# A change to a kernel

A Trainium2 kernel in Tile. Each change is traced through the code before it is run; then its result is given, and at the end why.

## The inputs

From the reference program:

~~~python
D_MODEL = 1024
BATCH = 1
SEQ = 1024
DEPTH = 2
N_A = max(1, DEPTH // 2)
N_B = DEPTH - N_A
D_RNN = 1280
RNN_BLOCKS = 10
RNN_BW = D_RNN // RNN_BLOCKS
CONV_WIDTH = 4
LRU_C = 8.0
N_HEADS = 8
QK_NOPE = 128
QK_ROPE = 64
V_DIM = 128
KV_RANK = 256
Q_RANK = 384
ROPE_THETA = 10000.0
Q_BLOCK = 128
ATTN_SCALE = (QK_NOPE + QK_ROPE) ** -0.5
EPS = 1e-6
kernel_name = "yoco_rglru_mla_hybrid"
_drawn_inputs = setup_inputs
def setup_inputs(seed: int = 0) -> dict:
    key = jax.random.key(seed)
    ks = jax.random.split(key, 24)
    f32 = jnp.float32
    nrm = lambda k, shape, fan_in: jax.random.normal(k, shape, f32) * (fan_in ** -0.5)
    gain = lambda k, shape: 1.0 + 0.02 * jax.random.normal(k, shape, f32)
    small = lambda k, shape: 0.01 * jax.random.normal(k, shape, f32)
    u = jax.random.uniform(ks[8], (N_A, D_RNN), f32, 0.9, 0.999)
    a0 = u ** (1.0 / LRU_C)
    lam = jnp.log(a0) - jnp.log1p(-a0)
    return {
        "x": jax.random.normal(ks[0], (BATCH, SEQ, D_MODEL), f32),
        "norm_a": gain(ks[1], (N_A, D_MODEL)),
        "w_in_a": nrm(ks[2], (N_A, D_MODEL, 2 * D_RNN), D_MODEL),
        "conv_w": nrm(ks[3], (N_A, CONV_WIDTH, D_RNN), CONV_WIDTH),
        "conv_b": small(ks[4], (N_A, D_RNN)),
        "w_rg": nrm(ks[5], (N_A, RNN_BLOCKS, RNN_BW, RNN_BW), RNN_BW),
        "b_rg": small(ks[6], (N_A, D_RNN)),
        "w_ig": nrm(ks[7], (N_A, RNN_BLOCKS, RNN_BW, RNN_BW), RNN_BW),
        "b_ig": small(ks[9], (N_A, D_RNN)),
        "lru_lambda": lam,
        "w_out_a": nrm(ks[10], (N_A, D_RNN, D_MODEL), D_RNN),
        "norm_kv": gain(ks[11], (D_MODEL,)),
        "w_dkv": nrm(ks[12], (D_MODEL, KV_RANK + QK_ROPE), D_MODEL),
        "kv_norm": gain(ks[13], (KV_RANK,)),
        "w_uk": nrm(ks[14], (KV_RANK, N_HEADS, QK_NOPE), KV_RANK),
        "w_uv": nrm(ks[15], (KV_RANK, N_HEADS, V_DIM), KV_RANK),
        "norm_b": gain(ks[16], (N_B, D_MODEL)),
        "w_in_b": nrm(ks[17], (N_B, D_MODEL, Q_RANK + N_HEADS * V_DIM), D_MODEL),
        "q_norm": gain(ks[18], (N_B, Q_RANK)),
        "w_uq": nrm(ks[19], (N_B, Q_RANK, N_HEADS, QK_NOPE + QK_ROPE), Q_RANK),
        "w_out_b": nrm(ks[20], (N_B, N_HEADS * V_DIM, D_MODEL), N_HEADS * V_DIM),
        "final_norm": gain(ks[21], (D_MODEL,)),
    }
def setup_inputs(seed=0):
    import zlib
    import numpy as np
    out = dict(_drawn_inputs(seed))
    spreads = {}
    factors = {'norm_a': 5.453,
     'b_rg': 8.0,
     'b_ig': 8.0,
     'norm_kv': 8.0,
     'kv_norm': 8.0,
     'norm_b': 8.0,
     'q_norm': 8.0,
     'final_norm': 2.748}
    for name, (base, spread) in spreads.items():
        noise = np.random.default_rng([zlib.crc32(name.encode()), seed]).standard_normal(out[name].shape)
        drawn = base * np.exp(spread * noise) if base else spread * noise
        out[name] = __import__('jax').numpy.asarray(drawn.astype(out[name].dtype))
    for name, factor in factors.items():
        out[name] = (out[name] * factor).astype(out[name].dtype)
    return out
~~~

## The kernel

This version passes the check below.

~~~python
from contextlib import ExitStack
import numpy as np
import concourse.bass as bass
import concourse.tile as tile
from concourse import mybir
from concourse.masks import make_identity
F32 = mybir.dt.float32
F32R = mybir.dt.float32r
AF = mybir.ActivationFunctionType
ALU = mybir.AluOpType
AX = mybir.AxisListType
PSUM = bass.MemoryType.PSUM
DRAM = bass.MemoryType.DRAM
S = 1024
D = 1024
NKT = 8
NCT = 10
NH = 8
EPS = 1e-6
SCALE = 192 ** -0.5
NEG = -1e30
P = 128
NPAGES = 36
NSPILL = 6
WPRI = 100
GSIG = 0
WOUT_AT = (0, 2, 4)
DPART = ((0, 0, 2), (0, 2, 4), (0, 4, 6), (1, 0, 2), (1, 2, 4), (1, 4, 6))
PEORD = 0
TLS = 0
DEPQ = "gpsimd"
LOOK = 2
KQ_AT = (0, 1, 1, 1, 0, 1, 0, 0)
V0_AT = (1, 1, 1, 1, 0)
V_AT = (0, 0, 0, 0, 0, 0, 1, 1)
D_AT = (0, 1, 1, 1, 1, 1, 1, 1)
PVD = 1
VQB = 4
TF = 2
HW = 512
_E = mybir.EngineType
SPN = (14, 5)
PG1 = 1
CHUNKS = ((0, 512), (512, 256), (768, 256))
FINAL = ((0, 2, "vector", "sync"), (6, 8, "gpsimd", "scalar"), (2, 4, "vector", "sync"), (4, 6, "vector", "sync"))
GADD = (1, 3)
MAN0 = "SAD"
NA, CW, CB, BR, BI, LAM, NKV, KVN, NB, QN, FN, NVEC = 0, 8, 48, 58, 68, 78, 88, 96, 98, 106, 109, 117
def trunk(tc, xT, wina, vecs, wgate, wouta, winc, wuk, wuv, wuq, wuqr, woutb, rope, outT, dbg=None):
    nc = tc.nc
    V, A, T, G = nc.vector, nc.scalar, nc.tensor, nc.gpsimd
    dbg = dbg or {}
    DQ = getattr(nc, DEPQ)
    es = ExitStack()
    if PEORD:
        es.enter_context(tc.manual_schedule(engines={mybir.EngineType.PE}))
    con = es.enter_context(tc.tile_pool(name="con", bufs=1))
    pgs = es.enter_context(tc.tile_pool(name="pgs", bufs=NPAGES))
    wp = es.enter_context(tc.tile_pool(name="wp", bufs=4))
    dp = es.enter_context(tc.tile_pool(name="dp", bufs=1, space=DRAM))
    uid = [0]
    def nm(s):
        uid[0] += 1
        return f"{s}_{uid[0]}"
    def page(dt=F32R):
        return pgs.tile([P, S], dt, tag="pg", name=nm("pg"))
    def f(ap):
        return ap.bitcast(F32)
    def hl(src, hi, lo):
        A.activation(out=hi, in_=src, func=AF.Copy)
        V.tensor_tensor(out=lo, in0=src, in1=f(hi), op=ALU.subtract)
    def wload(src, n, gain=None, tag="w", pool=wp, rb=2, hb=4, pri=True, cast=False):
        with tc.high_priority(offset=WPRI if pri else 0):
            raw = pool.tile([P, n], F32, tag=tag + "r", bufs=rb, name=nm("wr"))
            hi = pool.tile([P, n], F32R, tag=tag + "h", bufs=hb, name=nm("wh"))
            lo = pool.tile([P, n], F32R, tag=tag + "l", bufs=hb, name=nm("wl"))
            nc.sync.dma_start(out=raw, in_=src)
            if gain is not None:
                k = n // P
                r3 = raw.rearrange("p (k m) -> p k m", m=P)
                V.tensor_tensor(out=r3, in0=r3, in1=gain.unsqueeze(2).to_broadcast([P, k, P]), op=ALU.mult)
            if cast:
                G.dma_start(out=hi, in_=src)
                V.tensor_tensor(out=lo, in0=raw, in1=f(hi), op=ALU.subtract)
            else:
                hl(raw, hi, lo)
        return hi, lo
    def wtile(src, nk, gain=None, step=4, cast=False):
        ks = []
        for k0 in range(0, nk, step):
            k1 = min(nk, k0 + step)
            hi, lo = wload(src[:, k0 * P:k1 * P], (k1 - k0) * P, None if gain is None else gain[:, k0:k1], cast=cast)
            for k in range(k1 - k0):
                ks.append((hi[:, k * P:(k + 1) * P], lo[:, k * P:(k + 1) * P]))
        return ks
    def mm3(ps, w, r, first, last):
        T.matmul(out=ps, lhsT=w[0], rhs=r[0], start=first, stop=False)
        T.matmul(out=ps, lhsT=w[0], rhs=r[1], start=False, stop=False)
        T.matmul(out=ps, lhsT=w[1], rhs=r[0], start=False, stop=last)
    def mmt(ps, ws, rs, sl, first=True, last=True):
        n = len(ws)
        for k in range(n):
            mm3(ps, ws[k], (rs[k][0][:, sl], rs[k][1][:, sl]), first and k == 0, last and k == n - 1)
    def hs(h):
        return slice(h * HW, (h + 1) * HW)
    vec = con.tile([P, NVEC], F32, name="vec")
    nc.sync.dma_start(out=vec, in_=vecs)
    tiny = con.tile([P, 1], F32, name="tiny")
    V.memset(tiny, 1e-30)
    atab = con.tile([P, 1], F32, name="atab")
    onesd = con.tile([P, P], F32, name="onesd")
    V.memset(onesd, 1.0)
    onesr = con.tile([P, P], F32R, name="onesr")
    V.tensor_copy(out=onesr, in_=onesd)
    def rstd(acc_half, out, ps, inv, y, u, parts=None):
        if parts is None:
            T.matmul(out=ps, lhsT=onesd, rhs=acc_half, start=True, stop=True)
        else:
            hl(acc_half, *parts)
            T.matmul(out=ps, lhsT=onesr, rhs=parts[0], start=True, stop=False)
            T.matmul(out=ps, lhsT=onesr, rhs=parts[1], start=False, stop=True)
        newton(out, ps, inv, y, u)
    def newton(out, ps, inv, y, u):
        A.activation(out=y, in_=ps, func=AF.Abs_reciprocal_sqrt, scale=inv)
        V.tensor_tensor(out=u, in0=y, in1=y, op=ALU.mult)
        V.scalar_tensor_tensor(out=u, in0=ps, scalar=inv, in1=u, op0=ALU.mult, op1=ALU.mult)
        V.scalar_tensor_tensor(out=out, in0=u, scalar=-3.0, in1=y, op0=ALU.add, op1=ALU.mult)
    def sumsq(acc, sq, first, n):
        if first:
            V.scalar_tensor_tensor(out=acc, in0=acc, scalar=EPS * n / P, in1=sq, op0=ALU.add, op1=ALU.add)
        else:
            V.tensor_tensor(out=acc, in0=acc, in1=sq, op=ALU.add)
    def byr(out, src, r):
        V.scalar_tensor_tensor(out=out, in0=src, scalar=-0.5, in1=r, op0=ALU.mult, op1=ALU.mult)
    ident = con.tile([P, P], F32, name="ident")
    make_identity(nc, ident)
    mask = con.tile([P, P], F32, name="mask")
    G.memset(mask, 0.0)
    G.affine_select(out=mask, in_=mask, compare_op=ALU.is_ge, fill=NEG, base=0, pattern=[[-1, P]], channel_multiplier=1)
    pr_ = ExitStack()
    rbp = pr_.enter_context(tc.tile_pool(name="rbp", bufs=1))
    pa = ExitStack()
    ta = pa.enter_context(tc.tile_pool(name="ta", bufs=2))
    pp = ExitStack()
    psp = pp.enter_context(tc.tile_pool(name="psp", bufs=8, space=PSUM))
    def tt(dt=F32):
        return ta.tile([P, HW], dt, tag="t", bufs=14, name=nm("t"))
    def pst():
        return psp.tile([P, HW], F32, tag="ps", name=nm("ps"))
    spc = con.tile([P, 2, NCT], F32, name="spc")
    lam = vec[:, LAM:LAM + NCT]
    def softplus():
        tl_ = [con.tile([P, NCT], F32, name=f"sp{i}") for i in range(5)]
        ti = con.tile([P, NCT], mybir.dt.int32, name="spi")
        y, n, fr, p_, q = tl_
        V.tensor_scalar(out=y, in0=lam, scalar1=-1.0, scalar2=None, op0=ALU.mult)
        yield
        V.tensor_tensor(out=y, in0=y, in1=lam, op=ALU.min)
        yield
        V.tensor_scalar(out=y, in0=y, scalar1=-87.0, scalar2=None, op0=ALU.max)
        yield
        V.tensor_scalar(out=n, in0=y, scalar1=1.4426950408889634, scalar2=None, op0=ALU.mult)
        yield
        V.tensor_copy(out=ti, in_=n)
        yield
        V.tensor_copy(out=n, in_=ti)
        yield
        V.scalar_tensor_tensor(out=fr, in0=n, scalar=-0.693359375, in1=y, op0=ALU.mult, op1=ALU.add)
        yield
        V.scalar_tensor_tensor(out=fr, in0=n, scalar=2.12194440e-4, in1=fr, op0=ALU.mult, op1=ALU.add)
        yield
        c = 1.0
        cs = []
        for k in range(1, 13):
            c /= k
            cs.append(c)
        V.tensor_scalar(out=p_, in0=fr, scalar1=cs[-1], scalar2=None, op0=ALU.mult)
        yield
        for k in range(len(cs) - 2, -1, -1):
            V.scalar_tensor_tensor(out=p_, in0=p_, scalar=cs[k], in1=fr, op0=ALU.add, op1=ALU.mult)
            yield
        V.tensor_scalar(out=n, in0=n, scalar1=127.0, scalar2=8388608.0, op0=ALU.add, op1=ALU.mult)
        yield
        V.tensor_copy(out=ti, in_=n)
        yield
        V.scalar_tensor_tensor(out=y, in0=p_, scalar=1.0, in1=ti.bitcast(F32), op0=ALU.add, op1=ALU.mult)
        yield
        V.tensor_scalar(out=n, in0=y, scalar1=2.0, scalar2=None, op0=ALU.add)
        yield
        V.reciprocal(out=fr, in_=n)
        yield
        V.tensor_tensor(out=fr, in0=fr, in1=y, op=ALU.mult)
        yield
        V.tensor_tensor(out=q, in0=fr, in1=fr, op=ALU.mult)
        yield
        V.tensor_scalar(out=p_, in0=q, scalar1=1.0 / 19, scalar2=None, op0=ALU.mult)
        yield
        for k in (17, 15, 13, 11, 9, 7, 5, 3):
            V.scalar_tensor_tensor(out=p_, in0=p_, scalar=1.0 / k, in1=q, op0=ALU.add, op1=ALU.mult)
            yield
        V.scalar_tensor_tensor(out=p_, in0=p_, scalar=1.0, in1=fr, op0=ALU.add, op1=ALU.mult)
        yield
        V.tensor_scalar(out=n, in0=lam, scalar1=-1.0, scalar2=0.0, op0=ALU.mult, op1=ALU.max)
        yield
        V.scalar_tensor_tensor(out=n, in0=p_, scalar=2.0, in1=n, op0=ALU.mult, op1=ALU.add)
        yield
        for i, s in enumerate((-8.0, 8.0)):
            V.tensor_scalar(out=spc[:, i, :], in0=n, scalar1=s, scalar2=None, op0=ALU.mult)
            yield
    accp = rbp.tile([P, S], F32, tag="rb", bufs=1, name="accp")
    wx, wg, xs, xrs = [], [], [], []
    def xload(k):
        xr = page(F32)
        nc.sync.dma_start(out=xr, in_=xT[:, k, :])
        xrs.append(xr)
    def xsplit(k):
        g = vec[:, NA + k:NA + k + 1]
        xh, xl = page(), page()
        A.activation(out=xh, in_=xrs[k], func=AF.Copy, scale=g)
        V.scalar_tensor_tensor(out=xl, in0=xrs[k], scalar=g, in1=f(xh), op0=ALU.mult, op1=ALU.subtract)
        xs.append((xh, xl))
    def wraw(src, k0):
        raw = wp.tile([P, 4 * P], F32, tag="wr", bufs=2, name=nm("wr"))
        nc.sync.dma_start(out=raw, in_=src[:, k0 * P:(k0 + 4) * P])
        return raw
    def wsplit(raw, ks):
        hi = wp.tile([P, 4 * P], F32R, tag="wh", bufs=4, name=nm("wh"))
        lo = wp.tile([P, 4 * P], F32R, tag="wl", bufs=4, name=nm("wl"))
        hl(raw, hi, lo)
        ks += [(hi[:, k * P:(k + 1) * P], lo[:, k * P:(k + 1) * P]) for k in range(4)]
    def squares(k):
        if k == 0:
            A.activation(out=accp, in_=xrs[k], func=AF.Square)
        else:
            A.activation(out=xrs[k], in_=xrs[k], func=AF.Square)
            if k in GADD:
                G.tensor_tensor(out=accp, in0=accp, in1=xrs[k], op=ALU.add)
            else:
                sumsq(accp, xrs[k], k == 7, D)
    warm = pst()
    for i in range(14):
        T.matmul(out=warm[:, 0:P], lhsT=onesd, rhs=onesd, start=True, stop=True)
    rb = accp
    with tc.manual_schedule(engines={dict(S=_E.SP, A=_E.Activation, D=_E.DVE, P=_E.PE, G=_E.Pool)[c] for c in MAN0}):
        A.activation(out=atab, in_=onesd[:, 0:1], func=AF.Abs_reciprocal_sqrt)
        sp = softplus()
        def step(n):
            for _ in range(n):
                next(sp, None)
        xload(0)
        r = [wraw(wina[0], 0)]
        r.append(wraw(wina[NCT], 0))
        xload(1)
        xload(2)
        xload(3)
        step(SPN[0])
        xsplit(0)
        wsplit(r[0], wx)
        wsplit(r[1], wg)
        r = [wraw(wina[0], 4), wraw(wina[NCT], 4)]
        for k in range(4, NKT):
            xload(k)
        xsplit(1)
        step(SPN[1])
        squares(0)
        xsplit(2)
        step(SPN[1])
        squares(1)
        xsplit(3)
        step(SPN[1])
        wsplit(r[0], wx)
        wsplit(r[1], wg)
        step(SPN[1])
        for k in range(4, NKT):
            xsplit(k)
            step(SPN[1])
            squares(k - 2)
            step(SPN[1])
        ws = wload(wgate[0], 2 * P, tag="s", pool=ta, rb=1, hb=1)
        squares(6)
        squares(7)
        step(99)
        ps0 = [pst() for _ in range(4)]
        for k in range(NKT):
            for i in range(4):
                mm3(ps0[i], (wx, wg)[i // 2][k], (xs[k][0][:, hs(i % 2)], xs[k][1][:, hs(i % 2)]), k == 0, k == NKT - 1)
        for h in range(2):
            t1, t2 = tt(), tt()
            rstd(accp[:, hs(h)], rb[:, hs(h)], pst(), 1.0 / D, t1, t2)
    ys = []
    def conv(ct, ps):
        cwv = [vec[:, CW + NCT * j + ct:CW + NCT * j + ct + 1] for j in range(4)]
        cbv = vec[:, CB + ct:CB + ct + 1]
        xcs = []
        xb_prev = None
        for h in range(2):
            xb = ta.tile([P, 3 + HW], F32, tag="xb", name=nm("xb"))
            if h == 0:
                V.memset(xb[:, 0:3], 0.0)
            else:
                V.tensor_copy(out=xb[:, 0:3], in_=xb_prev[:, HW:HW + 3])
            byr(xb[:, 3:], ps[h], rb[:, hs(h)])
            xb_prev = xb
            xc = tt()
            A.activation(out=xc, in_=xb[:, 3:], func=AF.Identity, scale=cwv[3], bias=cbv)
            for j in (2, 1, 0):
                V.scalar_tensor_tensor(out=xc, in0=xb[:, j:j + HW], scalar=cwv[j], in1=xc, op0=ALU.mult, op1=ALU.add)
            xch = tt(F32R)
            xcl = tt(F32R)
            hl(xc, xch, xcl)
            xcs.append((xc, xch, xcl))
        return xcs
    def gates_a(ct, wg, pgs_):
        gt = page(F32)
        for h in range(2):
            if pgs_ is None:
                pg = pst()
                mmt(pg, wg, xs, hs(h))
            else:
                pg = pgs_[h]
            gf = gt[:, hs(h)]
            byr(gf, pg, rb[:, hs(h)])
            if GSIG:
                sg = tt()
                A.activation(out=sg, in_=gf, func=AF.Sigmoid)
                V.tensor_tensor(out=gf, in0=gf, in1=sg, op=ALU.mult)
            else:
                A.activation(out=gf, in_=gf, func=AF.Silu)
        return gt
    def rgig(ct, ws, xcs):
        rgh, rgl = ws
        st = []
        for h in range(2):
            xc, xch, xcl = xcs[h]
            pr, pi = pst(), pst()
            mm3(pr, (rgh[:, 0:P], rgl[:, 0:P]), (xch, xcl), True, True)
            mm3(pi, (rgh[:, P:], rgl[:, P:]), (xch, xcl), True, True)
            thr, thi = tt(), tt()
            A.activation(out=thr, in_=pr, func=AF.Sigmoid, bias=vec[:, BR + ct:BR + ct + 1])
            A.activation(out=thi, in_=pi, func=AF.Sigmoid, bias=vec[:, BI + ct:BI + ct + 1])
            V.tensor_tensor(out=xc, in0=xc, in1=thi, op=ALU.mult)
            st.append((xc, thr))
        return st
    def tail(ct, st, gt):
        av = []
        for h in range(2):
            xc, thr = st[h]
            th, a_ = tt(), tt()
            A.activation(out=th, in_=thr, func=AF.Tanh, scale=spc[:, 1, ct:ct + 1])
            A.activation(out=a_, in_=thr, func=AF.Exp, scale=spc[:, 0, ct:ct + 1])
            A.activation(out=thr, in_=a_, func=AF.Square)
            V.scalar_tensor_tensor(out=thr, in0=thr, scalar=1.0, in1=th, op0=ALU.add, op1=ALU.mult)
            av.append(a_)
        yh, yl = page(), page()
        for h in range(2):
            b_, thr = st[h]
            A.activation(out=thr, in_=thr, func=AF.Sqrt, bias=tiny)
            V.tensor_tensor(out=b_, in0=b_, in1=thr, op=ALU.mult)
            V.tensor_tensor_scan(out=b_, data0=av[h], data1=b_, initial=0.0 if h == 0 else st[0][0][:, HW - 1:HW],
                                 op0=ALU.mult, op1=ALU.add)
            gf = gt[:, hs(h)]
            V.tensor_tensor(out=gf, in0=gf, in1=b_, op=ALU.mult)
            hl(gf, yh[:, hs(h)], yl[:, hs(h)])
        ys.append((yh, yl))
    prev = None
    for ct in range(NCT):
        ps = ps0[:2] if ct == 0 else psn
        pg1 = pg1 if ct == 1 else None
        if ct:
            ws = wload(wgate[ct], 2 * P, tag="s", pool=ta, rb=1, hb=1, cast=True)
        if ct + 1 < NCT:
            wx = wtile(wina[ct + 1], NKT, cast=True)
        else:
            wo = wtile(wouta[0], NCT)
        xcs = conv(ct, ps)
        gt = gates_a(ct, wg, (ps0[2:], pg1, None)[min(ct, 2)])
        if prev is not None:
            tail(*prev)
        if ct + 1 < NCT:
            wg = wtile(wina[NCT + ct + 1], NKT, cast=True)
            psn = [pst(), pst()]
            for h in range(2):
                mmt(psn[h], wx, xs, hs(h))
            if ct == 0:
                pg1 = [pst(), pst()]
                for h in range(PG1):
                    mmt(pg1[h], wg, xs, hs(h))
            prev = (ct, rgig(ct, ws, xcs), gt)
            if ct == 0:
                for h in range(PG1, 2):
                    mmt(pg1[h], wg, xs, hs(h))
    pso = [pst(), pst()]
    for h in range(2):
        mmt(pso[h], wo[:8], ys, hs(h), last=False)
    tail(ct, rgig(ct, ws, xcs), gt)
    if 'y' in dbg:
        for ct in range(NCT):
            nc.sync.dma_start(out=dbg['y'][ct, 0], in_=f(ys[ct][0]))
            nc.sync.dma_start(out=dbg['y'][ct, 1], in_=f(ys[ct][1]))
    gkv, gb = vec[:, NKV:NKV + NKT], vec[:, NB:NB + NKT]
    order = [(winc[m], NKT, gkv if m < 3 else gb) for m in range(6 + NH)]
    wq_ = []
    def wnext():
        if order:
            wq_.append(wtile(*order.pop(0)))
        return wq_.pop(0)
    x1d = dp.tile([NKT, P, S], F32, name="x1d")
    xs1 = [(page(), page()) for _ in range(NKT)]
    acc1 = rbp.tile([P, S], F32, tag="rb", bufs=1, name="acc1")
    def out_a(dt, h, po):
        xr = ta.tile([P, HW], F32, tag="xb", name=nm("xr"))
        nc.sync.dma_start(out=xr, in_=xT[:, dt, hs(h)])
        x1 = tt()
        V.tensor_tensor(out=x1, in0=po, in1=xr, op=ALU.add)
        hl(x1, xs1[dt][0][:, hs(h)], xs1[dt][1][:, hs(h)])
        DQ.dma_start(out=x1d[dt, :, hs(h)], in_=x1)
        if dt == 0:
            A.activation(out=acc1[:, hs(h)], in_=x1, func=AF.Square)
        else:
            sq = tt()
            A.activation(out=sq, in_=x1, func=AF.Square)
            sumsq(acc1[:, hs(h)], sq, dt == 1, D)
    w1 = wtile(wouta[1], NCT)
    ps1 = [pst(), pst()]
    for h in range(2):
        mmt(ps1[h], w1[:8], ys, hs(h), last=False)
    for dt, w, pp_ in ((0, wo, pso), (1, w1, ps1)):
        for h in range(2):
            mmt(pp_[h], w[8:], ys[8:], hs(h), first=False)
            out_a(dt, h, pp_[h])
    for dt in range(2, NKT):
        w = wtile(wouta[dt], NCT)
        if dt + 1 == NKT:
            wq_.append(wtile(*order.pop(0)))
        for h in range(2):
            po = pst()
            mmt(po, w, ys, hs(h))
            out_a(dt, h, po)
    if 'x1' in dbg:
        for k in range(NKT):
            nc.sync.dma_start(out=dbg['x1'][k, 0], in_=f(xs1[k][0]))
            nc.sync.dma_start(out=dbg['x1'][k, 1], in_=f(xs1[k][1]))
    pa.close()
    pc = ExitStack()
    tcp = pc.enter_context(tc.tile_pool(name="tcp", bufs=2, reuse_waits="tile"))
    cs = tcp.tile([P, S], F32, name="cs", bufs=1)
    sn = tcp.tile([P, S], F32, name="sn", bufs=1)
    nc.sync.dma_start(out=cs, in_=rope[0])
    nc.sync.dma_start(out=sn, in_=rope[1])
    def parts2():
        return [tcp.tile([P, HW], F32R, tag=t, name=nm(t)) for t in ("th", "tl")]
    def lowrank(n):
        return ([(page(), page()) for _ in range(n)], [page(F32) for _ in range(n)],
                [tcp.tile([P, HW], F32, tag=f"acc{h}", name=nm("acc"), bufs=1) for h in range(2)])
    def raw_in(st, j, h, ps):
        _, ts, acc = st
        t = ts[j][:, hs(h)]
        byr(t, ps, r1[:, hs(h)])
        if j == 0:
            A.activation(out=acc[h], in_=t, func=AF.Square)
        else:
            sq = tcp.tile([P, HW], F32, tag="t1", name=nm("sq"))
            A.activation(out=sq, in_=t, func=AF.Square)
            sumsq(acc[h], sq, j == 1, P * len(ts))
    def normed(st, gcol, fac):
        out, ts, acc = st
        n = len(ts)
        gs = tcp.tile([P, n], F32, tag="gs", name=nm("gs"))
        V.tensor_scalar(out=gs, in0=vec[:, gcol:gcol + n], scalar1=-0.5 * fac, scalar2=None, op0=ALU.mult)
        for h in range(2):
            t1 = tcp.tile([P, HW], F32, tag="t1", name=nm("t1"))
            t2 = tcp.tile([P, HW], F32, tag="t2", name=nm("t2"))
            rstd(acc[h], acc[h], pst(), 1.0 / (P * n), t1, t2, parts2())
            for j in range(n):
                t = ts[j][:, hs(h)]
                V.scalar_tensor_tensor(out=t, in0=t, scalar=gs[:, j:j + 1], in1=acc[h], op0=ALU.mult, op1=ALU.mult)
                hl(t, out[j][0][:, hs(h)], out[j][1][:, hs(h)])
        return out
    r1 = acc1
    skv = lowrank(2)
    pk = [[pst(), pst()] for _ in range(2)]
    for j in range(2):
        w = wnext()
        if j == 0:
            for h in range(2):
                mmt(pk[j][h], w[:7], xs1, hs(h), last=False)
            for h in range(2):
                mmt(pk[j][h], w[7:], xs1[7:], hs(h), first=False)
        else:
            for h in range(2):
                mmt(pk[j][h], w, xs1, hs(h))
    for h in range(2):
        t1 = tcp.tile([P, HW], F32, tag="t1", name=nm("t1"))
        t2 = tcp.tile([P, HW], F32, tag="t2", name=nm("t2"))
        rstd(acc1[:, hs(h)], r1[:, hs(h)], pst(), 1.0 / D, t1, t2, parts2())
    for j in range(2):
        for h in range(2):
            raw_in(skv, j, h, pk[j][h])
    sgn = con.tile([P, 1], F32, name="sgn")
    for j in range(4):
        V.memset(sgn[32 * j:32 * j + 32, :], -1.0 if j % 2 == 0 else 1.0)
    w = wnext()
    R1, R2 = page(), page()
    for h in range(2):
        ps = pst()
        mmt(ps, w, xs1, hs(h))
        ta_ = tcp.tile([P, HW], F32, tag="ka", name=nm("ka"))
        tb_ = tcp.tile([P, HW], F32, tag="kb", name=nm("kb"))
        byr(ta_, ps, r1[:, hs(h)])
        for j in range(4):
            i = j ^ 1
            DQ.dma_start(out=tb_[32 * j:32 * j + 32, :], in_=ta_[32 * i:32 * i + 32, :])
        V.tensor_tensor(out=ta_, in0=ta_, in1=cs[:, hs(h)], op=ALU.mult)
        V.scalar_tensor_tensor(out=tb_, in0=tb_, scalar=sgn, in1=sn[:, hs(h)], op0=ALU.mult, op1=ALU.mult)
        V.tensor_tensor(out=ta_, in0=ta_, in1=tb_, op=ALU.add)
        hl(ta_, R1[:, hs(h)], R2[:, hs(h)])
    ckv = normed(skv, KVN, 1.0)
    sq_ = lowrank(3)
    for j in range(3):
        w = wnext()
        for h in range(2):
            ps = pst()
            mmt(ps, w, xs1, hs(h))
            raw_in(sq_, j, h, ps)
    gd = dp.tile([NH, P, S], F32, name="gd")
    def gate_b(j):
        w = wnext()
        gt = page(F32)
        for h in range(2):
            ps = pst()
            mmt(ps, w, xs1, hs(h))
            g = gt[:, hs(h)]
            byr(g, ps, r1[:, hs(h)])
            t = tcp.tile([P, HW], F32, tag="t1", name=nm("tg"))
            A.activation(out=t, in_=g, func=AF.Sigmoid)
            V.tensor_tensor(out=g, in0=g, in1=t, op=ALU.mult)
        DQ.dma_start(out=gd[j], in_=gt)
    gate_b(0)
    cq = normed(sq_, QN, SCALE)
    gate_b(1)
    qsd = dp.tile([4, 2 * P, S], F32, name="qsd")
    for g in range(2):
        wa, wb = wtile(wuqr[2 * g], 3), wtile(wuqr[2 * g + 1], 3)
        for h in range(2):
            pA, pB = pst(), pst()
            mmt(pA, wa, cq, hs(h))
            mmt(pB, wb, cq, hs(h))
            for c, (o1, o2, op) in enumerate(((cs, sn, ALU.subtract), (sn, cs, ALU.add))):
                t1 = tcp.tile([P, HW], F32, tag="t1", name=nm("t1"))
                t2 = tcp.tile([P, HW], F32, tag="t2", name=nm("t2"))
                V.tensor_tensor(out=t1, in0=pA, in1=o1[:, hs(h)], op=ALU.mult)
                V.tensor_tensor(out=t2, in0=pB, in1=o2[:, hs(h)], op=ALU.mult)
                V.tensor_tensor(out=t1, in0=t1, in1=t2, op=op)
                th = tcp.tile([P, HW], F32R, tag="th", name=nm("th"))
                tl = tcp.tile([P, HW], F32R, tag="tl", name=nm("tl"))
                hl(t1, th, tl)
                DQ.dma_start(out=qsd[c, g * P:(g + 1) * P, hs(h)], in_=f(th))
                DQ.dma_start(out=qsd[2 + c, g * P:(g + 1) * P, hs(h)], in_=f(tl))
    for j in range(2, NH):
        gate_b(j)
    pc.close()
    pr_.close()
    pp.close()
    pt = ExitStack()
    tp = pt.enter_context(tc.tile_pool(name="tp", bufs=2, reuse_waits="tile"))
    pss = es.enter_context(tc.tile_pool(name="pss", bufs=2, space=PSUM, reuse_waits="tile"))
    def pm():
        return pss.tile([P, HW], F32, tag="pm", bufs=4, name=nm("pm"))
    vt = {}
    def kq(hd):
        wk, wq = wtile(wuk[hd], 2), wtile(wuq[hd], 3)
        k, q = (page(), page()), (page(), page())
        qs = tp.tile([P, S], F32R, tag="qs", name=nm("qs"))
        for c in range(4):
            nc.sync.dma_start(out=f(qs[32 * c:32 * c + 32, :]), in_=qsd[c, 32 * hd:32 * hd + 32, :])
        def proj(w, src, dst, h):
            ps = pm()
            mmt(ps, w, src, hs(h))
            hl(ps, dst[0][:, hs(h)], dst[1][:, hs(h)])
        work = [lambda a=a, h=h: proj(*a, h) for a in ((wq, cq, q), (wk, ckv, k)) for h in range(2)]
        return (k, q, qs), work
    def vals(pair, half):
        if half == 0:
            vt[pair] = []
        uh, ul = wload(wuv[pair], 512)
        t = (page(), page())
        vt[pair].append(t)
        def piece(sp):
            ps = pm()
            for sb in range(2):
                o = ps[:, sb * 256:(sb + 1) * 256]
                c0 = (half * 4 + sp * 2 + sb) * P
                for kt in range(2):
                    ch, cl = ckv[kt][0][:, c0:c0 + P], ckv[kt][1][:, c0:c0 + P]
                    u = slice(kt * 256, (kt + 1) * 256)
                    T.matmul(out=o, lhsT=ch, rhs=uh[:, u], start=kt == 0, stop=False)
                    T.matmul(out=o, lhsT=ch, rhs=ul[:, u], start=False, stop=False)
                    T.matmul(out=o, lhsT=cl, rhs=uh[:, u], start=False, stop=kt == 1)
            hl(ps, t[0][:, hs(sp)], t[1][:, hs(sp)])
        return [lambda sp=sp: piece(sp) for sp in range(2)]
    def scores(hd, qb, k, q, qs):
        nk = (qb + 1) * P
        ps = pss.tile([P, S], F32, tag="s", name=nm("s"))
        ql = slice(qb * P, nk)
        o = P if nk == 5 * P else 0
        sc = ps[:, o:o + nk]
        for c0, c1 in ((0, min(nk, HW - o)), (HW - o, nk)):
            if c0 >= c1:
                continue
            c = slice(c0, c1)
            T.matmul(out=sc[:, c], lhsT=q[0][:, ql], rhs=k[0][:, c], start=True, stop=False)
            T.matmul(out=sc[:, c], lhsT=q[0][:, ql], rhs=k[1][:, c], start=False, stop=False)
            T.matmul(out=sc[:, c], lhsT=q[1][:, ql], rhs=k[0][:, c], start=False, stop=False)
            T.matmul(out=sc[:, c], lhsT=qs[:, ql], rhs=R1[:, c], start=False, stop=False)
            T.matmul(out=sc[:, c], lhsT=qs[:, ql], rhs=R2[:, c], start=False, stop=True)
        V.tensor_tensor(out=sc[:, ql], in0=sc[:, ql], in1=mask, op=ALU.add)
        m = tp.tile([P, 1], F32, tag="m", bufs=4, name=nm("m"))
        V.tensor_reduce(out=m, in_=sc, axis=AX.X, op=ALU.max, negate=True)
        p_ = page(F32)
        l = tp.tile([P, 1], F32, tag="l", bufs=4, name=nm("l"))
        A.activation(out=p_[:, 0:nk], in_=sc, func=AF.Exp, bias=m, accum_out=l)
        V.reciprocal(out=l, in_=l)
        V.tensor_scalar(out=p_[:, 0:nk], in0=p_[:, 0:nk], scalar1=l, scalar2=None, op0=ALU.mult)
        return p_
    def transposes(qb, p_, pts):
        for b0 in range(0, qb + 1, 4):
            b1 = min(qb + 1, b0 + 4)
            ps = pm()
            for b in range(b0, b1):
                T.transpose(out=ps[:, (b - b0) * P:(b - b0 + 1) * P], in_=p_[:, b * P:(b + 1) * P], identity=ident)
            th, tl = pts[b0 // 4]
            c = (qb % 4) * P
            src = ps[:, 0:(b1 - b0) * P].rearrange("p (k q) -> p k q", q=P)
            hl(src, th[:, 0:b1 - b0, c:c + P], tl[:, 0:b1 - b0, c:c + P])
    def pv(hd, g, pts):
        ps = pm()
        v = vt[hd // 2]
        nb = 4 * (g + 1)
        for b in range(nb):
            c = slice(max(0, b - 4 * g) * P, HW)
            vs = slice((b % 4) * 256 + (hd % 2) * P, (b % 4) * 256 + (hd % 2) * P + P)
            vh, vl = v[b // 4][0][:, vs], v[b // 4][1][:, vs]
            th, tl = pts[b // 4][0][:, b % 4, c], pts[b // 4][1][:, b % 4, c]
            T.matmul(out=ps[:, c], lhsT=vh, rhs=th, start=b == 0, stop=False)
            T.matmul(out=ps[:, c], lhsT=vh, rhs=tl, start=False, stop=False)
            T.matmul(out=ps[:, c], lhsT=vl, rhs=th, start=False, stop=b == nb - 1)
        y = gates[hd][:, hs(g)]
        V.tensor_tensor(out=y, in0=ps, in1=y, op=ALU.mult)
        if g == 0:
            ysb[hd] = (page(), page())
        hl(y, ysb[hd][0][:, hs(g)], ysb[hd][1][:, hs(g)])
        if hd < NSPILL and g == 1:
            for i in range(2):
                DQ.dma_start(out=ysd[hd, i], in_=f(ysb[hd][i]))
    gates = []
    ysb = [None] * NH
    ysd = dp.tile([NSPILL, 2, P, S], F32, name="ysd")
    def yload(hd):
        ysb[hd] = (page(), page())
        for i in range(2):
            nc.sync.dma_start(out=f(ysb[hd][i]), in_=ysd[hd, i])
    wob = []
    def wout(dt):
        w = (page(), page())
        for c in range(2):
            raw = wp.tile([P, HW], F32, tag="wr", bufs=2, name=nm("wr"))
            nc.sync.dma_start(out=raw, in_=woutb[dt, :, hs(c)])
            if c == 0:
                G.dma_start(out=w[0], in_=woutb[dt])
            V.tensor_tensor(out=w[1][:, hs(c)], in0=raw, in1=f(w[0][:, hs(c)]), op=ALU.subtract)
        wob.append([(w[0][:, k * P:(k + 1) * P], w[1][:, k * P:(k + 1) * P]) for k in range(NKT)])
    ahead = {}
    def dpart(dt, k0, k1):
        if k0 == 0:
            ahead[dt] = pm()
        mmt(ahead[dt], wob[dt][k0:k1], ysb[k0:k1], hs(0), first=k0 == 0, last=False)
    heads = {}
    heads[0], kqwork = kq(0)
    for wk in kqwork:
        wk()
    kqwork = []
    vwork = vals(0, 0) + vals(0, 1)
    dwork = []
    items = [(hd, qb) for hd in range(NH) for qb in range(8)]
    pend = {}
    pts = {}
    late = []
    for i in range(LOOK):
        pend[items[i]] = scores(*items[i], *heads[0])
    for i, (hd, qb) in enumerate(items):
        if qb == 0:
            gt = page(F32)
            nc.sync.dma_start(out=gt, in_=gd[hd])
            gates.append(gt)
            if hd + 1 < NH:
                heads[hd + 1], kqwork = kq(hd + 1)
            else:
                dwork = [lambda a=a: dpart(*a) for a in DPART]
        if qb == VQB and hd // 2 + 1 < NH // 2:
            vwork = vals(hd // 2 + 1, hd % 2)
        if i + LOOK < len(items):
            nh = items[i + LOOK]
            if nh[1] == 0 and nh[0]:
                while kqwork:
                    kqwork.pop(0)()
            pend[nh] = scores(*nh, *heads[nh[0]])
        for wl, n in ((kqwork, KQ_AT[qb]), (vwork, V0_AT[qb] if hd == 0 and qb < 5 else V_AT[qb]), (dwork, D_AT[qb])):
            for _ in range(min(n, len(wl))):
                wl.pop(0)()
        g = qb // 4
        if qb % 4 == 0:
            pts[hd, g] = [tuple(tp.tile([P, 4, HW], F32R, tag=f"pt{i}", name=nm("pt")) for i in range(2)) for _ in range(g + 1)]
        if late and i - late[0][0] >= PVD:
            pv(*late.pop(0)[1:])
        transposes(qb, pend.pop((hd, qb)), pts[hd, g])
        if qb % 4 == 3:
            late.append((i, hd, g, pts.pop((hd, g))))
        if hd == NH - 1:
            for j in range(2 * qb, min(2 * qb + 2, NSPILL)):
                yload(j)
            if qb in WOUT_AT:
                wout(len(wob))
    while late:
        pv(*late.pop(0)[1:])
    while dwork:
        dwork.pop(0)()
    for dt in range(len(wob), NKT):
        wout(dt)
    pt.close()
    pd = ExitStack()
    td = pd.enter_context(tc.tile_pool(name="td", bufs=2, reuse_waits="tile"))
    fn = td.tile([P, NKT], F32, name="fn", bufs=1)
    V.tensor_scalar(out=fn, in0=vec[:, FN:FN + NKT], scalar1=-0.5, scalar2=None, op0=ALU.mult)
    def root(n, ps, out):
        t1 = td.tile([P, n], F32, tag="t1", name=nm("t1"))
        t2 = td.tile([P, n], F32, tag="t2", name=nm("t2"))
        newton(out, ps, 1.0 / D, t1, t2)
    def final(c, n, x2s, acc):
        ps = pm()[:, 0:n]
        T.matmul(out=ps, lhsT=onesd, rhs=acc, start=True, stop=True)
        root(n, ps, acc)
        for dt in range(NKT):
            V.scalar_tensor_tensor(out=x2s[dt], in0=x2s[dt], scalar=fn[:, dt:dt + 1], in1=acc, op0=ALU.mult, op1=ALU.mult)
            nc.sync.dma_start(out=outT[dt, :, c], in_=x2s[dt])
    todo = None
    for c0, n in CHUNKS:
        c = slice(c0, c0 + n)
        lastc = c0 + n == S
        x2s = []
        acc = td.tile([P, n], F32, tag="acc", name=nm("acc"))
        if lastc:
            xl = []
            for d in (0, 4):
                pg = page(F32)[:, 0:4 * n].rearrange("p (d s) -> p d s", s=n)
                nc.sync.dma_start(out=pg, in_=x1d[d:d + 4, :, c].rearrange("d p s -> p d s"))
                xl.append(pg)
        for dt in range(NKT):
            if lastc:
                x2 = xl[dt // 4][:, dt % 4, :]
            else:
                x2 = td.tile([P, n], F32, tag="x2", name=nm("x2"), bufs=12)
                nc.sync.dma_start(out=x2, in_=x1d[dt, :, c])
            k0 = 0
            if c0 == 0 and dt in ahead:
                po = ahead[dt]
                k0 = max(a[2] for a in DPART if a[0] == dt)
            else:
                po = pm()[:, 0:n]
            mmt(po, wob[dt][k0:], ysb[k0:], c, first=k0 == 0)
            V.tensor_tensor(out=x2, in0=po, in1=x2, op=ALU.add)
            if dt == 0:
                A.activation(out=acc, in_=x2, func=AF.Square)
            else:
                sq = td.tile([P, n], F32, tag="sq", name=nm("sq"))
                A.activation(out=sq, in_=x2, func=AF.Square)
                if lastc and dt == NKT - 1:
                    ps = pm()[:, 0:n]
                    T.matmul(out=ps, lhsT=onesd, rhs=acc, start=True, stop=False)
                    T.matmul(out=ps, lhsT=onesd, rhs=sq, start=False, stop=True)
                else:
                    sumsq(acc, sq, dt == 1, D)
            if lastc:
                A.activation(out=x2, in_=x2, func=AF.Copy, scale=fn[:, dt:dt + 1])
            x2s.append(x2)
            if dt == 1 and todo:
                final(*todo)
        todo = (c, n, x2s, acc)
    root(n, ps, acc)
    for d0, d1, eng, q in FINAL:
        x = xl[d0 // 4][:, d0 % 4:d0 % 4 + d1 - d0, :]
        for dt in range(d1 - d0):
            getattr(nc, eng).tensor_tensor(out=x[:, dt, :], in0=x[:, dt, :], in1=acc, op=ALU.mult)
        getattr(nc, q).dma_start(out=outT[d0:d1, :, c].rearrange("d p s -> p d s"), in_=x)
    pd.close()
    es.close()
def layouts(i):
    a = {k: np.asarray(v) for k, v in i.items()}
    c = np.ascontiguousarray
    def tiles(w, mt):
        k, m = w.shape
        return c(w.reshape(k // P, P, m // mt, mt).transpose(2, 1, 0, 3).reshape(m // mt, P, -1))
    def cols(v):
        return v.reshape(-1, P).T
    o = {}
    o["xT"] = c(a["x"][0].T.reshape(NKT, P, S).transpose(1, 0, 2))
    o["wina"] = tiles(a["w_in_a"][0], P)
    vec = [cols(a["norm_a"][0])] + [cols(a["conv_w"][0][j]) for j in range(4)]
    vec += [cols(a[n][0]) for n in ("conv_b", "b_rg", "b_ig", "lru_lambda")]
    vec += [cols(a["norm_kv"]), cols(a["kv_norm"]), cols(a["norm_b"][0]), cols(a["q_norm"][0]), cols(a["final_norm"])]
    o["vecs"] = c(np.concatenate(vec, axis=1))
    o["wgate"] = c(np.concatenate([a["w_rg"][0], a["w_ig"][0]], axis=2))
    o["wouta"] = tiles(a["w_out_a"][0], P)
    dkv, inb = a["w_dkv"], a["w_in_b"][0]
    o["winc"] = tiles(np.concatenate([dkv, dkv[:, 256:], inb], axis=1), P)
    o["wuk"] = tiles(a["w_uk"].reshape(256, -1), P)
    o["wuv"] = tiles(a["w_uv"].reshape(256, -1), 256)
    uq = a["w_uq"][0]
    o["wuq"] = tiles(c(uq[:, :, :128]).reshape(384, -1), P)
    r = uq[:, :, 128:].reshape(384, 2, 4, 2, 32).transpose(0, 1, 3, 2, 4)
    o["wuqr"] = tiles(c(r).reshape(384, 512), P)
    o["woutb"] = tiles(a["w_out_b"][0], P)
    inv = (10000.0 ** (-np.arange(0, 64, 2) / 64.0)).astype(np.float32)
    ang = np.arange(S, dtype=np.float32)[None, :] * np.tile(inv, 4)[:, None]
    o["rope"] = c(np.stack([np.cos(ang), np.sin(ang)]).astype(np.float32))
    return o
def kernel(**inputs):
    import concourse.bacc as _bacc
    from concourse.bass_utils import run_bass_kernel_spmd as _run
    arrays = layouts(inputs)
    nc = _bacc.Bacc("TRN2", target_bir_lowering=False, num_devices=1)
    args = [nc.dram_tensor(n, v.shape, mybir.dt.from_np(v.dtype), kind="ExternalInput").ap() for n, v in arrays.items()]
    out = nc.dram_tensor("outT", (NKT, P, S), F32, kind="ExternalOutput").ap()
    with tile.TileContext(nc, schedule_with_timeline_sim=bool(TLS)) as tc:
        trunk(tc, *args, out)
    r = _run(nc, [arrays], core_ids=[0])
    y = r.results[0]["outT"].reshape(D, S)
    return np.ascontiguousarray(y.T)[None]
~~~

## The check

Each version is built for the chip and then run in the instruction-level simulator with its race detector on. The run must end, and the outputs must be finite and agree with the reference within bounds. A version can fail by a data race, a semaphore race, a deadlock, NaN or inf, wrong values, a read of memory that it has not written, or a refusal by the build. The simulator fills memory that was never written with NaN and refuses most reads of bytes that still belong to an earlier tile. Tile gives a tile its slot at its first write; tiles of one tag take their slots in the order in which the code first writes them, while other ready work may be reordered; a deadlock over slots is found when the kernel is built. The race detector takes semaphore waits and drains, with what follows from them, as order. Queue order serves between TensorE's matmuls and transposes, except in the row-tile case below; on another engine it does not order a compute instruction's write after an earlier compute instruction's read, whatever the distance. It also counts as data races, when nothing orders them, two engines on one PSUM bank and 32-partition quadrant, reads included; two matmuls from different row tiles of one tiling mode into one bank and quadrant; and two Pool instructions in which different Q7 cores both read or both write the same 16 partitions, the cores being counted from each operand's start partition. A wait on an engine's compute instruction covers its earlier compute instructions. Most reads of SBUF or PSUM bytes last written under another tensor's name are refused, padding included.

## Change 1, to the kernel above

~~~diff
--- before.py
+++ after.py
@@ -24,18 +24,18 @@
 NSPILL = 6
 WPRI = 100
 GSIG = 0
-WOUT_AT = (0, 2, 4)
+WOUT_AT = (0, 1, 3)
 DPART = ((0, 0, 2), (0, 2, 4), (0, 4, 6), (1, 0, 2), (1, 2, 4), (1, 4, 6))
 PEORD = 0
 TLS = 0
 DEPQ = "gpsimd"
 LOOK = 2
-KQ_AT = (0, 1, 1, 1, 0, 1, 0, 0)
+KQ_AT = (1, 0, 1, 0, 2, 0, 0, 0)
 V0_AT = (1, 1, 1, 1, 0)
 V_AT = (0, 0, 0, 0, 0, 0, 1, 1)
 D_AT = (0, 1, 1, 1, 1, 1, 1, 1)
 PVD = 1
-VQB = 4
+VQB = 3
 TF = 2
 HW = 512
 _E = mybir.EngineType
~~~

### Trace

1. The diff has three hunks of constants.
 - `WOUT_AT` goes to (0, 1, 3): when `wout` takes `pg` pages and `wr` slots in head 7.
 - `KQ_AT` goes to (1, 0, 1, 0, 2, 0, 0, 0): when the four `proj` pieces of the next head run, touching `pm` banks, `pg` pages and `wh`/`wl` weights.
 - `VQB` goes from 4 to 3: when `vwork` is replaced by `vals(hd // 2 + 1, hd % 2)`, touching `vt`, `wh`/`wl` and pages.

2. `WOUT_AT`. Do all weights exist in time? `wout(len(wob))` runs at the end of qb 0, 1 and 3, giving wob[0], wob[1], wob[2]. `D_AT` pops nothing at qb 0, then (0,0,2), (0,2,4), (0,4,6) at qb 1, 2, 3 and (1,0,2) at qb 4. wob[0] and wob[1] precede their use. `yload` covers heads 0 and 1 at qb 0, 2 and 3 at qb 1, 4 and 5 at qb 2, each before the matching dpart. The order closes.

3. Do the 36 pages still suffice in head 7? At qb 4, after `scores(7, 6)`: R1/R2 2, k and q 4, vt[3] 4, gate 1, reloaded ysb 12, ysb[6] 2, wob 6, probabilities of qb 4, 5, 6 3, and ysb[7] 2 at `pv`. That is 36. In the old placement `wob` holds 6 only from the end of qb 4. `transposes` frees the qb 4 page before the next `scores`, so the count holds at 36 and no cycle forms.

4. `KQ_AT`. Are four pieces run before the next head's scores? Pops are 1 at qb 0, 1 at qb 2, 2 at qb 4, total 4. With `LOOK = 2`, the next head's first scores come at qb 6, where `while kqwork` drains any rest. Both halves of q and k are written. The q pages start at qb 0 instead of qb 1: in an even head this is ckv 4, cq 6, R 2, current k/q 4, next q 2, values 8 (old and current pair), gates 2, probabilities 3, ysb 2 = 33. This fits.

5. Do the weight slots bear it? Each head loads two `wh` tiles (wk, wq) and at most one for values, against `bufs=4`. Every replaced tile has its readers earlier in the code: the seventh tile of the phase, for vals(1,0), replaces that of vals(0,0), last read at qb 1. In PSUM, head 7 holds at most two `ahead` tiles out of four `pm`, leaving two to rotate. No deadlock appears.

6. `VQB`, first trips. Initially `vwork = vals(0, 0) + vals(0, 1)`, four closures. In head 0 the pop uses `V0_AT` (1, 1, 1, 1, 0):
 - qb 0 pops vals(0,0) piece 0.
 - qb 1 pops vals(0,0) piece 1.
 - qb 2 pops vals(0,1) piece 0.
 - qb 3 should pop vals(0,1) piece 1.
Does the replacement come first? `if qb == VQB and hd // 2 + 1 < NH // 2:` stands above the `for wl, n in (...)` loop. At qb 3 it assigns `vwork = vals(1, 0)` while one closure remains. That closure is dropped, and the qb 3 pop runs piece 0 of vals(1,0). With 4, all four had been popped.

7. Does anything else write those bytes? The dropped piece held the only `hl(ps, t[0][:, hs(sp)], t[1][:, hs(sp)])` for half = 1, sp = 1, that is columns 512:1024 of both pages in vt[0][1]. vt[0] is not rebuilt. Its first half is written at qb 2, so both pages own slots with their upper halves unwritten.

8. Are they read? `pv(0, 1, ...)` is run at head 1, qb 0, with nb = 8. For b = 6, `vs` = slice(512, 640), and `v[b // 4]` is vt[0][1]; the matmuls take `lhsT=vh` and `lhsT=vl` from there. For b = 7 it is 768:896. Head 1 reads 640:768 and 896:1024. The page pool has rotated through all its slots in the earlier phases, so those bytes still belong to an earlier tile. The simulator refuses this read.

9. Later heads: after head 0, V_AT pops at qb 6 and 7 only. Head 0 itself pops vals(1,0) piece 0 at qb 3 and piece 1 at qb 6; every later head's two pieces go at qb 6 and 7. No further piece is lost.

10. Weighing: slots, PSUM and ordering close for all three hunks. The one fault is certain on every schedule: the upper half of vt[0][1] is never written and is read by `pv` for heads 0 and 1. Refusal at that read would come before any NaN or wrong value could reach an output. The forecast is a read of memory that was not written under that tile.

Verdict before the run: it reads memory that it has not written, or goes out of bounds (chance of passing: 2 in 100).

### Result

The version read memory that it had not written, or went out of bounds.

~~~text
RuntimeError: Attempt to read data for sbuf tensor pg_876_4624 (id: 755) accessed memory that's potentially conflicting with
  - pg_469_2426 (line 66, 
~~~

## Trying a fix

Steps 6 to 8 found it. The refused `pg_876_4624` is likely a page of vt[0][1]; `pg_469_2426` is the earlier tile still holding the bytes, and the message is cut after its line 66. The repair must keep the fourth closure; appending does so and leaves `VQB` at 3.

~~~diff
--- before.py
+++ after.py
@@ -698,5 +698,5 @@
                 dwork = [lambda a=a: dpart(*a) for a in DPART]
         if qb == VQB and hd // 2 + 1 < NH // 2:
-            vwork = vals(hd // 2 + 1, hd % 2)
+            vwork = vwork + vals(hd // 2 + 1, hd % 2)
         if i + LOOK < len(items):
             nh = items[i + LOOK]
~~~

At head 0, qb 3 now pops the last piece of vals(0,1), before `pv` of head 1, qb 0 needs it. The pieces of vals(1,0) follow at qb 6 and 7. Later heads append to an empty list. The vals(1,0) weight tile displaces that of vals(0,0), read by qb 1. The new risk is slot pressure: recounted pages peak at exactly 36 in head 7, so a hidden deadlock is unlikely. Chance of passing: 92 in 100.

The patched version passed the check.

The run confirms the cure under the checker; the patched version was not run on a chip. The fourth closure writes the missing columns before `pv` needs them, and no order is added beyond that. The three changed constants stay. Against the version before the change nothing is given up: the two pieces of `vals(1, 0)` run at qb 6 and 7 of head 0, as they did with `VQB = 4`. The code shows no other place to mend.

## Why change 1 failed

The deciding rule is in the code: every queued piece must run before `pv` reads the columns that this piece alone writes, so no assignment to `vwork` may discard a closure that has not run. The list must be empty, or the new list must keep what is left, as the patch does. Before the change nothing in the code enforced that. `VQB = 4` protected the line, because `V0_AT` had popped all four closures by the end of qb 3.

On a chip heads 0 and 1 would multiply stale bytes as values, so harm is expected (not run).

The trace in hindsight. The forecast was right, by the real cause. Step 6 decided it by placing the assignment above the pop at qb 3; steps 7 and 8 carried it to the unwritten columns and their reader.

Step 1 says "The diff has three hunks of constants": the printed diff has one hunk with three changed constants, which does not touch the finding. These counts hold when redone: 36 pages in head 7 at qb 4, 33 at an even head's qb 0, four `proj` pops, the seventh weight tile replacing that of `vals(0, 0)`.

The patched version keeps the three changed constants, so its pass settles, for the checker and for the three together, the doubts of steps 2 to 5 about pages, weight slots and `pm` banks. No run tested one of them alone.

To carry over. When a constant moves the point where a queue of deferred closures is reassigned, count the pops made before that point and check that the list is empty or that the new list keeps what is left. If closures are lost, find which tile columns they alone would write and whether anything reads those columns.
